# A change to a kernel

A Trainium2 kernel in raw Bass. Each change is traced through the code before it is run; then its result is given, and at the end why.

## The inputs

From the reference program:

~~~python
D_MODEL = 1024
BATCH = 1
SEQ = 512
DEPTH = 1
HEAD_DIM = 64
NSA_HEADS = 8
NSA_KV = 2
NSA_REP = NSA_HEADS // NSA_KV
RWKV_HEADS = 8
NSA_WIDTH = NSA_HEADS * HEAD_DIM
RWKV_WIDTH = RWKV_HEADS * HEAD_DIM
MIX_WIDTH = NSA_WIDTH + RWKV_WIDTH
KV_WIDTH = NSA_KV * HEAD_DIM
ROPE_DIM = HEAD_DIM // 4
ROPE_THETA = 500000.0
CMP_BLOCK = 32
CMP_STRIDE = 16
CMP_HIDDEN = 256
SEL_BLOCK = 64
SEL_TOPK = 8
WINDOW = 512
Q_BLOCK = 128
DECAY_RANK = 64
ICLR_RANK = 64
RWKV_SHIFT_WIDTH = 3 * RWKV_WIDTH + DECAY_RANK + ICLR_RANK
IN_SIZES = (NSA_WIDTH, KV_WIDTH, KV_WIDTH, KV_WIDTH, KV_WIDTH, KV_WIDTH, KV_WIDTH,
            3 * NSA_HEADS, NSA_WIDTH, RWKV_SHIFT_WIDTH, RWKV_WIDTH)
IN_WIDTH = sum(IN_SIZES)
SCALE = HEAD_DIM ** -0.5
RMS_EPS = 1e-6
GN_EPS = 64e-5
NEG_INF = -1e30
FORCE_BONUS = 1e3
DEPTH_2 = 2
CHUNK = 64
N_MIXERS = 2
MEM_LEN = 256
MEM_WIDTH = D_MODEL // 4
MEM_HEADS = 4
MEM_HEAD_DIM = MEM_WIDTH // MEM_HEADS
TOKEN_WIDTH = D_MODEL - MEM_WIDTH
GLA_HEADS = 4
def setup_inputs(seed=0):
    out = dict(first_inputs(seed))
    for name, value in second_inputs(seed + 1).items():
        if name != "x":
            out[name + "_2"] = value
    return out
def setup_inputs(seed=0):
    import zlib
    import numpy as np
    out = dict(_drawn_inputs(seed))
    spreads = {}
    factors = {'cmp_pos_k': 8.0,
     'decay_up': 8.0,
     'k_k': 3.784,
     'gn_b': 2.672,
     'mem_norm_2': 8.0,
     'gla_gate_b_2': 3.416,
     'gla_out_norm_2': 13.524,
     'mem_qk_norm_2': 8.0,
     'conv_b_2': 2.84}
    for name, (base, spread) in spreads.items():
        noise = np.random.default_rng([zlib.crc32(name.encode()), seed]).standard_normal(out[name].shape)
        drawn = base * np.exp(spread * noise) if base else spread * noise
        out[name] = __import__('jax').numpy.asarray(drawn.astype(out[name].dtype))
    for name, factor in factors.items():
        out[name] = (out[name] * factor).astype(out[name].dtype)
    return out
~~~

## The kernel

This version passes the check below. Parts that the changes do not touch are left out, as marked.

~~~python
import math
from contextlib import ExitStack
from dataclasses import dataclass
import numpy as np
import concourse.bass as bass
from concourse import mybir
F32 = mybir.dt.float32
F32R = mybir.dt.float32r
ACT = mybir.ActivationFunctionType
ALU = mybir.AluOpType
AX = mybir.AxisListType
P = 128
T = 512
TT = T // P
D = 1024
KD = D // P
SLAB = 256
HD = 64
# ... lines 19 to 21 left out
O_Q, O_KC, O_VC, O_KS, O_VS, O_KW, O_VW = 0, 512, 640, 768, 896, 1024, 1152
O_GL = 1280
O_GN = O_GL + 24
O_RW = O_GN + 512
O_GR = O_RW + 1664
CMP_N, CMP_H, CMP_B, CMP_S = 31, 256, 32, 16
CH = 64
# ... lines 29 to 31 left out
MEM = 256
TW = 768
DH = 6
GH, GK, GV = 4, 96, 192
# ... lines 36 to 50 left out
    def sb(self, name, shape, dt=F32):
        return self.stack.enter_context(self.nc.sbuf_tensor(f"{self.tag}_{name}", shape, dt))
    def ps(self, name, shape):
        return self.stack.enter_context(self.nc.psum_tensor(f"{self.tag}_p_{name}", shape, F32))
    def sems(self, *names):
        got = [self.nc.alloc_semaphore(f"{self.tag}_{n}") for n in names]
        self.stack.callback(SPENT.extend, got)
        return got
class Shelf:
    def __init__(self, nc, tag, at):
        self.nc, self.tag, self.at = nc, tag, at
    def sb(self, name, shape, dt=F32):
        self.at = -(-self.at // 32) * 32
        t = self.nc.alloc_sbuf_tensor_at(f"{self.tag}_{name}", shape, dt, offset=self.at)
        self.at += 4 * math.prod(shape[1:])
        assert self.at <= TOP, (self.tag, name, self.at)
        return t
    def over(self, tag, at):
        return Shelf(self.nc, tag, at)
def sems(nc, tag, *names):
    got = [nc.alloc_semaphore(f"{tag}_{n}") for n in names]
    SPENT.extend(got)
    return got
# ... lines 74 to 81 left out
    for what in plan:
# ... lines 83 to 87 left out
    for what in plan:
# ... lines 89 to 92 left out
class Ring:
# ... lines 94 to 100 left out
    def add(self, w):
        first = len(self.tiles)
# ... lines 103 to 136 left out
class Gained:
    signals = ("sq", "nhi", "nlo", "sum", "ss", "ln", "rstd", "ct", "col")
    def __init__(self, nc, signals, i, k, x, gain, hi, lo, sq, sm, rstd, bank, s_x, x_at, s_free, free_at, col=None,
                 col_bank=None, cols=0, direct=False):
        self.direct = direct
        self.nc, self.i, self.k, self.x, self.gain, self.hi, self.lo = nc, i, k, x, gain, hi, lo
        self.sq, self.sm, self.rstd, self.bank = sq, sm, rstd, bank
# ... lines 144 to 149 left out
    def pair(self, j):
# ... lines 151 to 153 left out
    def scalar(self, act):
# ... lines 155 to 169 left out
        nc.scalar.activation(self.rstd[:, :], self.bank[:, :], ACT.Ln, scale=1.0 / D,
                             bias=self.k["eps"][:, 0:1]).then_inc(self.s_ln, 1)
# ... lines 172 to 221 left out
    def __init__(self, nc, s_stop, i, ring, n0, tiles, banks, src, order, ready, x, outs, s_x, done=0):
        self.done = done
        self.nc, self.ring, self.n0, self.tiles, self.banks = nc, ring, n0, tiles, banks
        self.src, self.order, self.ready, self.x, self.outs, self.s_x = src, order, ready, x, outs, s_x
# ... lines 226 to 291 left out
        for kk in range(4):
# ... lines 293 to 302 left out
class PassedRows:
    def __init__(self, nc, s_stop, i, ring, n0, banks, src, order, ready, x, s_x, free):
        self.nc, self.ring, self.n0, self.banks, self.src, self.order = nc, ring, n0, banks, src, order
        self.ready, self.x, self.s_x, self.s_stop, self.stop0, self.free = ready, x, s_x, s_stop, 3 * i, free
    def one(self, pe, half, pos, kk, b):
        mm = product(self.nc, self.banks[half][b][:, :], self.ring.outputs(self.n0 + pos, kk % 2, b), self.src(self.order[kk]),
                     kk == 0, kk == KD - 1)
# ... lines 310 to 313 left out
    def whole(self, pe, half, pos, i, first=None):
        pe.wait_ge(self.ring.s_lo, self.n0 + pos + 1)
        for kk in (2 * i, 2 * i + 1):
# ... lines 317 to 342 left out
    def steps(self):
        at = {0: 3, 4: 4, 8: 5, 12: 6, 22: 7, 23: 8, 24: 9, 28: 10}
# ... lines 345 to 388 left out
class FeedForward:
# ... lines 390 to 392 left out
        self.m_hi, self.m_lo = shelf.sb("mhi", [P, FT, T], F32R), shelf.sb("mlo", [P, FT, T], F32R)
        self.taps, self.free = taps, None
        self.cv, self.sg, self.m = shelf.sb("cv", [P, 2, T]), shelf.sb("sg", [P, T]), shelf.sb("m", [P, T])
        (self.i_tp, self.s_sc, self.s_c0, self.s_c1, self.s_cv, self.s_sg, self.s_m, self.s_mh, self.s_ml) = signals
# ... lines 397 to 446 left out
    def conv(self, dve, j):
# ... lines 448 to 463 left out
        for b in (1, 0):
            dve.wait_ge(self.s_c1, 2 * (self.t0 + j) + 2 - b)
            ins = nc.vector.scalar_tensor_tensor(out=self.cv[:, b, 2:T], in0=acc[b][:, 0:T - 2], scalar=tap(4 * b),
# ... lines 467 to 492 left out
    def scalar(self, act):
# ... lines 494 to 496 left out
        for j in range(FT):
# ... lines 498 to 501 left out
            for b in (1, 0):
                act.wait_ge(self.s_sc, 2 * (self.t0 + j) + 2 - b)
                nc.scalar.activation(self.cv[:, b, :], acc[b][:, :], ACT.Identity, scale=self.taps[:, j, 4 * b + 2:4 * b + 3],
                                     bias=self.taps[:, j, 4 * b + 3:4 * b + 4]).then_inc(self.s_c0, 1)
# ... lines 506 to 534 left out
CT_G, CT_Q, CT_KC, CT_VC, CT_KS, CT_KW, CT_GN, CT_TILES = 0, 4, 8, 9, 10, 11, 12, 16
HALVES = [slice(64 * q, 64 * q + 64) for q in range(2)]
class LayerOneMemory:
    def __init__(self, nc, c, spare):
        a, b, top = c.ring_at, c.hi_at, c.sq_at
        self.other = [t[:, :, :].rearrange("p a c -> p (a c)") for t in spare]
        at = lambda tag, where, name, shape: Shelf(nc, f"l1{tag}", where).sb(name, shape)
        self.ct = at("c", top, "ct", [P, CT_TILES, T])
        self.sq, self.eg = at("q", top, "sq", [P, 2, T]), at("e", top, "eg", [P, 4, T])
        self.sw = at("w", top + 2048 * CT_GN, "sw", [P, TT, 512])
        self.vt = at("c", top + 32768, "vt", [P, TT, 256])
# ... lines 546 to 548 left out
        self.kv = at("k", r + 2048 * RT_WA, "kv", [P, 4, NCH, CH])
# ... lines 550 to 560 left out
        self.t1, self.t2 = at("n", x, "t1", [P, 2, T]), at("n", x + 4096, "t2", [P, 2, T])
        self.pr = at("n", x, "pr", [P, 4, T])
        self.plain = at("n", x, "plain", [P, CMP_H])
# ... lines 564 to 566 left out
        self.amx, self.ars, self.g_end = s.sb("amx", [P, 64]), s.sb("ars", [P, 64]), s.sb("gend", [P, 4, NCH])
        self.mean, self.var = s.sb("mean", [P, 32]), s.sb("var", [P, 32])
        self.abk = at("b", b, "abk", [P, 4, 4, NCH, CH])
# ... lines 570 to 576 stand in the diff
        self.mb = at("a", s.at, "mb", [P, 2, NCH, CH])
        self.s, self.s1, self.tmp = s.sb("s", [P, 2, 4, CH]), s.sb("s1", [P, 4, CH]), s.sb("tmp", [P, 4, CH])
        self.gt, self.gates = s.sb("gt", [24, T]), s.sb("gates", [P, TT, 24])
# ... lines 580 to 586 stand in the diff
        self.w2, self.hid = s.sb("w2", [P, 2, 2, P]), s.sb("hid", [P, 2, 2, 2 * CMP_N])
        self.swap, self.vc = s.sb("swap", [P, P]), s.sb("vc", [P, 2, HD])
        self.xp = at("x", a + 36864, "xp", [P, 2, HD, CMP_B // 2])
# ... lines 590 to 605 stand in the diff
        self.i_cos, self.i_sin, self.i_swap, self.i_pos, self.i_w2, self.i_ma, self.i_mm = sems(
            nc, "nsa", "icos", "isin", "iswap", "ipos", "iw2", "ima", "imm")
        self.i_other = sems(nc, "nsa", "iother0", "iother1")
# ... lines 609 to 620 stand in the diff
        sp.dma_start(m.pos[:, :, :], k["cmp_pos"]).then_inc(self.i_pos, 16)
        sp.wait_ge(*self.compressed)
        for kv, t0 in ((0, CT_KC), (1, CT_VC)):
            sp.dma_start(m.other[kv][0:64, :], m.ct[64:128, t0, :]).then_inc(self.i_other[kv], 16)
            sp.dma_start(m.other[kv][64:128, :], m.ct[0:64, t0, :]).then_inc(self.i_other[kv], 16)
# ... lines 626 to 631 left out
        for kv, i in ((0, 0), (1, 0), (0, 1), (1, 1), (0, 2), (1, 2), (0, 3)):
# ... lines 633 to 637 left out
    def load(self, sp, kv, i):
        c = slice(4 * i, 4 * i + 4)
        sp.dma_start(self.weights_of(kv, i), self.k["w1v" if kv else "w1k"][:, c, :]).then_inc(self.i_w1[i], 16)
# ... lines 641 to 644 left out
        for what, n, i in self.order:
# ... lines 646 to 651 left out
        for what, n, i in self.order:
# ... lines 653 to 666 left out
    def tensor(self, pe):
        nc, m, k, b = self.nc, self.m, self.k, self.b
        for what, n, i in self.order:
# ... lines 670 to 685 left out
                    mm = nc.tensor.transpose(b[3][:, 24 * t:24 * t + 24], m.gt[:, t * P:t * P + P], k["ident"][0:24, 0:24])
# ... lines 687 to 695 left out
            if what == "keys":
                pe.wait_ge(self.s_hid, 1)
                pe.wait_ge(self.s_t2, 1)
# ... lines 699 to 702 left out
                mm.then_inc(self.s_kv, 1)
            if what == "values":
# ... lines 705 to 712 left out
                mm.then_inc(self.s_kv, 1)
            if what == "scores" and n == 0:
                pe.wait_ge(self.s_kc, 1)
                pe.wait_ge(self.s_hid, 1)
                for h in range(4):
                    for t in range(TT):
                        c = (4 * h + t) * 32
                        for q, rows in enumerate(HALVES):
                            mm = nc.tensor.matmul(b[q][:, c:c + CMP_N], lhsT=m.ct[rows, CT_Q + h, t * P:t * P + P],
# ... lines 722 to 751 stand in the diff
        if i == 0:
            pe.wait_ge(*self.projected)
            pe.wait_ge(self.s_xp, 8)
            pe.wait_ge(self.s_pad, 1)
        pe.wait_ge(self.i_w1[i], 32)
        for j in range(4 * i, 4 * i + 4):
            for kv, rows in enumerate(HALVES):
# ... lines 759 to 800 stand in the diff
                nc.scalar.activation(m.gt[:, :], m.rt[0:24, RT_GL, :], ACT.Sigmoid).then_inc(self.s_gs, 1)
                nc.scalar.activation(m.ct[:, CT_GN:CT_GN + 4, :], m.ct[:, CT_GN:CT_GN + 4, :], ACT.Silu).then_inc(self.s_sg, 1)
            if what == "plain":
                act.wait_ge(self.s_h, 4)
                act.wait_ge(self.s_rot, 2)
                nc.scalar.activation(m.plain[:, :], b[0][:, 0:CMP_H], ACT.Copy).then_inc(self.s_plain, 1)
            if what == "lift":
                act.wait_ge(self.s_ht, 1)
                nc.scalar.activation(m.hid[:, :, :, :].rearrange("p v a c -> p a v c"),
                                     b[0][:, CMP_H:2 * CMP_H].rearrange("p (a v c) -> p a v c", a=2, v=2)[:, :, :, 0:2 * CMP_N],
                                     ACT.Silu).then_inc(self.s_hid, 1)
            if what == "softmax":
# ... lines 813 to 832 stand in the diff
                                     ).then_inc(self.s_pt, 1)
# ... lines 834 to 840 stand in the diff
        for what, n, i in self.order:
            if what == "rope":
                self.rope(dve, n)
            if what == "gates":
                dve.wait_ge(self.s_gt, 1)
                dve.wait_ge(self.i_mm, 16)
                self.nc.vector.tensor_copy(self.m.gates[:, :, :], self.b[3][:, 0:96].rearrange("p (t c) -> p t c", t=TT)
                                           ).then_inc(self.s_gate, 1)
                dve.wait_ge(self.s_gate, 1)
                first = self.m.gates[:, :, 0:24:3]
# ... lines 851 to 854 left out
            if what == "keys":
                dve.wait_ge(self.s_zero, 2)
                dve.wait_ge(self.s_kv, 1)
                self.nc.vector.tensor_copy(self.m.kc[:, :], self.b[2][:, 0:2 * CMP_N]).then_inc(self.s_kc, 1)
            if what == "values":
                dve.wait_ge(self.s_kv, 2)
                for j in range(4):
                    r = slice(32 * j, 32 * j + CMP_N)
                    ins = self.nc.vector.tensor_copy(self.m.vc[r, :, :],
                                                     self.b[3][r, 0:P].rearrange("p (g d) -> p g d", g=2))
                ins.then_inc(self.s_kc, 1)
            if what == "scores":
# ... lines 867 to 886 stand in the diff
        if n == 0:
            dve.wait_ge(self.i_sin, 16)
        if n >= 2:
            dve.wait_ge(self.s_rot, n - 1)
        self.nc.vector.tensor_tensor(self.m.t2[:, n % 2, :], self.b[2 + n % 2][:, :], self.m.sin[:, :], ALU.mult
                                     ).then_inc(self.s_t2, 1)
    def rotate(self, pool, n):
        nc, m, x = self.nc, self.m, self.m.ct[:, self.jobs[n], :]
# ... lines 895 to 901 left out
        nc.gpsimd.tensor_tensor(m.t1[:, n % 2, :], x, m.cos[:, :], ALU.mult).then_inc(self.s_t1, 1)
        pool.wait_ge(self.s_t1, n + 1)
        pool.wait_ge(self.s_t2, n + 1)
        nc.gpsimd.tensor_tensor(x, m.t1[:, n % 2, :], m.t2[:, n % 2, :], ALU.add).then_inc(self.s_rot, 1)
    def inputs(self, dve, cross):
# ... lines 907 to 910 left out
        for kv in range(2):
            if cross:
                dve.wait_ge(self.i_other[kv], 32)
            for half, rows in enumerate(HALVES):
# ... lines 915 to 917 left out
                self.nc.vector.tensor_tensor(
                    m.xp[rows, kv, CMP_N * g:CMP_N * g + CMP_N, :], ap,
                    m.pos[rows, kv, :].unsqueeze(1).broadcast_to([64, CMP_N, CMP_B // 2]), ALU.add).then_inc(self.s_xp, 1)
    def masked(self, dve, half):
        nc, m, C = self.nc, self.m, CMP_N
        if half == 0:
            dve.wait_ge(self.i_ma, 16)
        dve.wait_ge(self.s_cs, 1)
        c = slice(16 * half, 16 * half + 16)
        s3 = m.sc[:, c, 0:C]
        nc.vector.tensor_tensor(s3.rearrange("p (h t) c -> p h t c", h=4),
                                self.b[half][:, :].rearrange("p (h t c) -> p h t c", h=4, t=TT)[:, :, :, 0:C],
                                m.mask_add[:, :, 0:C].unsqueeze(1).broadcast_to([P, 4, TT, C]), ALU.add).then_inc(self.s_d, 1)
        dve.wait_ge(self.s_d, 2 * half + 1)
        nc.vector.tensor_reduce(m.mx[:, c], s3, AX.X, ALU.max).then_inc(self.s_mx, 1)
        dve.wait_ge(self.s_mx, half + 1)
        nc.vector.tensor_tensor(s3, s3, m.mx[:, c].unsqueeze(2).broadcast_to([P, 16, C]), ALU.subtract).then_inc(self.s_d, 1)
    def softmax(self, dve):
        nc, m, C = self.nc, self.m, CMP_N
        dve.wait_ge(self.s_e, 1)
        nc.vector.tensor_reduce(m.rs[:, :], m.sc[:, :, 0:C], AX.X, ALU.add).then_inc(self.s_n, 1)
        dve.wait_ge(self.s_n, 1)
        nc.vector.reciprocal(m.rs[:, :], m.rs[:, :]).then_inc(self.s_n, 1)
        dve.wait_ge(self.s_n, 2)
        dve.wait_ge(self.s_gate, 2)
        for q in range(2):
            r3 = m.rs[:, 16 * q:16 * q + 16].rearrange("p (h t) -> p h t", h=4)
# ... lines 945 to 977 stand in the diff
    order += [("key", 0, 0), ("key", 1, 0), ("decay", 0, 0), ("key", 2, 0), ("decay", 1, 0), ("key", 3, 0), ("decay", 2, 0),
              ("decay", 3, 0)]
    features = len(order)
    order += [("turn", i, 0) for i in range(8)]
    early = len(order)
    order += [("pair", n, 0) for n in range(8)]
    order += [("turn", i, 0) for i in range(8, 12)] + [("gate", 0, 0)] + [("pair", n, 0) for n in range(8, 16)]
    for n in range(20):
        order += [("level", n, 0)] + [("merge", n - 1, 0)] * (5 <= n <= 16) + [("step", n - 18, 0)] * (n >= 18)
# ... lines 987 to 997 left out
    def __init__(self, nc, k, m, col, banks, hi, lo, sparse, s_in, projected):
        self.nc, self.k, self.m, self.col, self.b, self.hi, self.lo, self.sparse = nc, k, m, col, banks, hi, lo, sparse
        self.s_in, self.projected = s_in, projected
        self.i_lora, self.i_w0, self.i_ds, self.i_sm = sems(nc, "rf", "ilora", "iw0", "ids", "ism")
        (self.s_d, self.s_mix, self.s_th, self.s_w, self.s_sw, self.s_a, self.s_aa, self.s_sq, self.s_ss, self.s_max, self.s_ln,
         self.s_en, self.s_key, self.s_rk, self.s_g, self.s_eg, self.s_bs, self.s_fin, self.s_wb) = sems(
            nc, "rf", "d", "mix", "th", "w", "sw", "a", "aa", "sq", "ss", "max", "ln", "en", "key", "rk", "g", "eg",
            "bs", "fin", "wb")
        self.s_pa, self.s_pm = sems(nc, "rc", "pa", "pm")
# ... lines 1007 to 1009 left out
         self.s_y, self.s_yc) = sems(nc, "rs", "pre", "prec", "as", "rhs", "pu", "u", "ds", "s1", "tmp", "st", "y", "yc")
# ... lines 1011 to 1019 left out
        for what, n, i in self.order:
# ... lines 1021 to 1027 left out
        for what, n, i in self.order:
# ... lines 1029 to 1057 left out
        for what, n, i in self.order:
# ... lines 1059 to 1077 left out
                nc.tensor.matmul(b[n % 2][:, :], lhsT=k["heads"][:, :], rhs=m.eg[:, n, :], start=True, stop=True
                                 ).then_inc(self.s_ss, 1)
# ... lines 1080 to 1094 left out
                nc.tensor.matmul(b[n % 2][:, :], lhsT=k["heads"][:, :], rhs=m.bonus[:, n, :], start=True, stop=True
                                 ).then_inc(self.s_bs, 1)
# ... lines 1097 to 1157 left out
    def turn(self, pe, n):
# ... lines 1159 to 1169 left out
    def pair(self, pe, n):
# ... lines 1171 to 1177 left out
        for c in range(4):
            cs = slice((c0 + c) * CH, (c0 + c + 1) * CH)
# ... lines 1180 to 1220 left out
    def step(self, pe, n):
# ... lines 1222 to 1248 left out
        for what, n, i in self.order:
# ... lines 1250 to 1345 left out
    def vector(self, dve):
        nc, m, b = self.nc, self.m, self.b
        for what, n, i in self.order:
            if what == "low":
                self.shift(dve, 0)
            if what == "decays":
# ... lines 1352 to 1354 left out
                nc.vector.tensor_tensor(m.sw[:, n, :], b[n % 2][:, :], m.w0[:, :], ALU.add).then_inc(self.s_wb, 1)
# ... lines 1356 to 1381 left out
                if n < 4:
                    self.update(dve, n)
            if what == "step" and n:
# ... lines 1385 to 1391 stand in the diff
                if n == 7:
                    nc.vector.memset(m.s[:, 0, :, :], 0.0).then_inc(self.s_st, 1)
                    dve.wait_ge(self.s_prec, 8)
            if what == "as":
                dve.wait_ge(self.s_as, n + 1)
                nc.vector.tensor_tensor(m.rhs[:, n % 2, :, :], b[0][:, 0:4 * CH].rearrange("p (i t) -> p i t", t=CH),
                                        m.av[:, :, n, :], ALU.add).then_inc(self.s_rhs, 1)
            if what == "ds" and n < NCH - 1:
# ... lines 1400 to 1407 left out
                nc.vector.tensor_tensor(m.s[:, (n + 1) % 2, :, :], m.tmp[:, :, :],
                                        m.g_end[:, :, n].unsqueeze(2).broadcast_to([P, 4, CH]), ALU.mult).then_inc(self.s_st, 1)
            if what == "gain":
                if n == 0:
                    dve.wait_ge(self.s_sg, 1)
# ... lines 1413 to 1457 left out
        r, kk, key = m.rt[:, RT_R + j, :], m.rt[:, RT_KK + j, :], m.rt[:, RT_K + j, :]
# ... lines 1459 to 1523 left out
class MemoryNorm:
# ... lines 1525 to 1533 left out
    def pair(self, j):
# ... lines 1535 to 1598 left out
class MemoryAgain:
# ... lines 1600 to 1603 left out
    def pair(self, j):
# ... lines 1605 to 1640 left out
class JoinedNorm:
# ... lines 1642 to 1644 left out
        self.nc, self.k, self.x, self.final, self.gain, self.both = nc, k, x, final, gain, both
        self.hi, self.lo, self.sq, self.rows, self.r1, self.rstd, self.banks = hi, lo, sq, rows, r1, rstd, banks
# ... lines 1647 to 1651 left out
    def pair(self, j):
# ... lines 1653 to 1675 left out
        nc.scalar.activation(self.rows, self.rows, ACT.Exp, scale=-0.5).then_inc(self.s_row, 1)
# ... lines 1677 to 1753 left out
        (self.i_t, self.i_b, self.i_l, self.s_b, self.s_row, self.s_d, self.s_pl, self.s_e, self.s_end, self.s_flat) = sems(
            nc, tag, "it", "ib", "il", "b", "row", "d", "pl", "e", "end", "flat")
# ... lines 1756 to 1830 left out
    def __init__(self, nc, tag, k, tiles, gain, s_in, at, s_g, sq, bank, bank_free, sq_free=None, gains=None):
        self.sq_free, self.gains = sq_free, gains
        self.nc, self.k, self.tiles, self.gain, self.s_in, self.at, self.s_g = nc, k, tiles, gain, s_in, at, s_g
        self.sq, self.bank, self.bank_free = sq, bank, bank_free
# ... lines 1835 to 1845 left out
        nc.scalar.activation(flat, flat, ACT.Exp, scale=-0.5).then_inc(self.s_r, 1)
# ... lines 1847 to 1851 left out
        self.nc.tensor.matmul(self.bank[:, :], lhsT=self.k["heads"][:, :], rhs=self.sq[:, :, :].rearrange("p j t -> p (j t)"),
                              start=True, stop=True).then_inc(self.s_ss, 1)
# ... lines 1854 to 1872 left out
class MemoryAttention:
    steps = [(p, t) for p in range(2) for t in range(TT)]
# ... lines 1875 to 1880 left out
        self.sq, self.pr, self.pt, self.hi, self.lo = sq, pr, pt, hi, lo
        self.b_s, self.b_t, self.b_o = banks[0:2], banks[2], banks[3]
        self.om, self.rq = om_shelf.sb("om", [P, TT, 4, HD]), shelf.sb("rqm", [P, 16])
        self.mx, self.nb, self.rs = (shelf.sb(n, [P, 8, 2]) for n in ("mxm", "nbm", "rsm"))
# ... lines 1885 to 1888 left out
        nc, N = self.nc, len(self.steps)
# ... lines 1890 to 1922 left out
        nc, N, k = self.nc, len(self.steps), self.k
# ... lines 1924 to 1930 left out
                mm = nc.tensor.matmul(self.b_o[:, c:c + 2], lhsT=self.sq[:, j, t * P:t * P + P], rhs=k["heads"][:, 0:P:HD],
                                      start=True, stop=True)
# ... lines 1933 to 1979 left out
        nc, N = self.nc, len(self.steps)
# ... lines 1981 to 2018 left out
    units = [(h, t) for h in range(DH) for t in range(TT)]
    order = [("squares", 0), ("query", 0), ("roots", 0)]
# ... lines 2021 to 2036 left out
        self.vt, self.s_v, self.v_at, self.bias, self.strip, self.lam = vt, s_v, v_at, bias, strip, lam
        self.sq, self.sc, self.pt, self.o, self.hi, self.lo = sq, sc, pt, o, hi, lo
        self.b_s, self.b_t, self.b_o = banks[0:2], banks[2], banks[3]
        self.gains, self.out_gain = gains, out_gain
        N = len(self.units)
        self.rq = shelf.sb("rq", [P, 3, 8])
        self.mx, self.rs, self.f = (shelf.sb(n, [P, N, 2]) for n in ("mx", "rs", "f"))
# ... lines 2044 to 2078 left out
        nc, N = self.nc, len(self.units)
        for what, n in self.order[a:b]:
# ... lines 2081 to 2434 left out
class GatedLinear:
# ... lines 2436 to 2686 left out
    def pick(self, dve, h):
# ... lines 2688 to 2699 left out
        ends = self.eg[:, h % 2, :].rearrange("p (c t) -> p c t", t=CH)[:, :, CH - 1]
# ... lines 2701 to 2703 left out
    def step(self, dve, h, i):
        nc = self.nc
        ends = self.eg[:, h % 2, :].rearrange("p (c t) -> p c t", t=CH)
        for c in range(2 * i, min(2 * i + 2, NCH - 1)):
            kv = (self.Y, self.Z)[c % 2][0:GK, 0:GV]
# ... lines 2709 to 2772 left out
class Layer:
# ... lines 2774 to 2782 left out
    def tensor(self, pe):
        proj = self.proj
        def first(pe, b):
# ... lines 2786 to 2812 left out
class PassedLayer:
# ... lines 2814 to 2822 left out
    def tensor(self, pe):
        proj = self.proj
        def first(pe, b):
# ... lines 2826 to 2893 left out
def second_layer(u, kt1, vt1):
# ... lines 2895 to 2906 left out
    qk, vt, strip = s.sb("qk", [P, 3, 2, T]), s.sb("vt", [P, TT, TW]), s.sb("strip", [P, 3, T])
# ... lines 2908 to 2910 left out
    sc, pad = s.sb("sc", [P, 3, 2, T]), s.sb("pad", [P, 64])
    pt_at = s.at
    pt = s.sb("pt", [P, 2, T])
# ... lines 2914 to 2916 left out
    pr = Shelf(nc, "pr", o_at).sb("x", [P, 3, 2, MEM])
# ... lines 2918 to 2921 left out
    first = u.output(0, None, lambda kk: (c.hi[:, kk, :], c.lo[:, kk, :]), list(range(KD)), lambda pe, kk: None, (S, D4))
# ... lines 2923 to 2926 left out
    bias = Bias(nc, "bias", k, Shelf(nc, "bi", sc_at), strip, lam, S[0:2], S[3][:, 296:298],
# ... lines 2928 to 2995 left out
def third_layer(u, low, kt1, vt1, at_k1, at_v1):
# ... lines 2997 to 3000 left out
    qk, vt = s.sb("qk", [P, 2 * GH, T]), s.sb("vt", [P, TT, TW])
    over = Shelf(nc, "l3s", s.at)
    mem = Shelf(nc, "l3m", s.at)
    mq, pr, pt = mem.sb("mq", [P, 2, T]), mem.sb("pr", [P, 3, 2, MEM]), mem.sb("pt", [P, 2, T])
# ... lines 3005 to 3014 left out
    def pair(h):
        return [qk[:, h, :], qk[:, GH + h, :]]
    def values(n, i):
# ... lines 3018 to 3087 left out
class Constants:
# ... lines 3089 to 3093 left out
    def first(self, sp, ring):
# ... lines 3095 to 3102 left out
    def vector(self, dve):
        self.nc.vector.memset(self.k["ones"][:, :], 1.0)
        for i, v in enumerate((EPS, GN_EPS, 16 * math.log(2.0), 1.0)):
            ins = self.nc.vector.memset(self.k["eps"][:, i:i + 1], v)
# ... lines 3107 to 3116 left out
def first_layer(nc, k, a, col, cols, x, c, m, banks):
# ... lines 3118 to 3136 left out
    values = proj.tokens(n, norm, 0, TT, m.vt[:, :, :], (norm.s_col, 1, m.col))
# ... lines 3138 to 3144 left out
    sparse = Sparse(nc, k, m, D4, c.hi, c.lo, projected, (proj.s_eva, values))
    recurrent = Recurrent(nc, k, m, c1, S, c.hi, c.lo, sparse, proj.s_evd, projected)
    sparse.slot_free, sparse.compressed = (ring.s_mm, over + 6), (proj.s_evd, compressed)
    sparse.scan_done, sparse.mixed = (recurrent.s_pre, 8), (recurrent.s_fin, 4)
# ... lines 3149 to 3152 left out
    first = ([0] + [1] * 4) * recurrent.early
    chunks, tail, keys = recurrent.early, recurrent.tail, sparse.order.index(("keys", 0, 0))
    split = recurrent.order.index(("pair", 8, 0))
# ... lines 3156 to 3162 stand in the diff
            ring.limit = over + 8
            constants.first(sp, ring)
            ring.load(sp, 2)
            constants.later(sp)
            recurrent.begin(sp)
            weave(first, proj.sync(sp), ticks(recurrent.sync(sp), recurrent.early))
            sparse.begin(sp)
# ... lines 3170 to 3176 stand in the diff
        @block.tensor
        def _(pe):
            constants.tensor(pe)
            one, dense = recurrent.tensor(pe), proj.tensor(pe)
            laid(opening, dense, ticks(norm.tensor(pe), norm.n))
            constants.matrices(pe)
            weave(first, dense, ticks(one, recurrent.early))
            laid(second + stats, one, sparse.tensor(pe))
# ... lines 3185 to 3251 left out
def shape_constants():
# ... lines 3253 to 3255 left out
    pair = np.kron(np.eye(2, dtype=f), np.ones((HD, HD), f))
# ... lines 3257 to 3312 left out
def rows(w, order):
    n = len(order) // 2
    v = w.reshape(-1, P, 2, 512)[order].reshape(n, 2, P, 2, 512).transpose(3, 0, 2, 1, 4)
    return np.ascontiguousarray(v).reshape(2 * n, P, TILE)
def lay_out(a):
# ... lines 3318 to 3321 left out
    w = a["w_in"][0]
    rw = lambda i: r(O_RW + 512 * i, O_RW + 512 * i + 512)
# ... lines 3324 to 3332 stand in the diff
        x["w2" + s] = np.concatenate([w2, w2], 2)
    x["cmp_pos"] = np.stack([a["cmp_pos_" + s][0].reshape(CMP_B // 2, P).T for s in "kv"], 1)
# ... lines 3335 to 3338 left out
    two = lambda v: np.concatenate([v, v])[:, None]
# ... lines 3340 to 3354 left out
    head = lambda b, h: [r(b + GK * h, b + GK * h + GK), r(2 * kq + 2 * TW, 2 * kq + 2 * TW + 16) if b + h == 0 else z(16), z(16)]
    both = lambda h: head(0, h) + head(kq, h)
    gate = lambda j: [r(2 * kq + TW + P * j, 2 * kq + TW + P * j + P)]
# ... lines 3358 to 3385 left out
~~~

## The check

Each version is built for the chip and then run in the instruction-level simulator with its race detector on. The run must end, and the outputs must be finite and agree with the reference within bounds. A version can fail by a data race, a semaphore race, a deadlock, NaN or inf, wrong values, a read of memory that it has not written, or a refusal by the build. The simulator fills memory that was never written with NaN and refuses most reads of bytes that still belong to an earlier tile. The race detector takes semaphore waits and drains, with what follows from them, as order. Queue order serves between TensorE's matmuls and transposes, except in the row-tile case below; on another engine it does not order a compute instruction's write after an earlier compute instruction's read, whatever the distance. It also counts as data races, when nothing orders them, two engines on one PSUM bank and 32-partition quadrant, reads included; two matmuls from different row tiles of one tiling mode into one bank and quadrant; and two Pool instructions in which different Q7 cores both read or both write the same 16 partitions, the cores being counted from each operand's start partition. A wait on an engine's compute instruction covers its earlier compute instructions. Most reads of SBUF or PSUM bytes last written under another tensor's name are refused, padding included.

## Change 1, to the kernel above

~~~diff
--- before.py
+++ after.py
@@ -570,7 +570,8 @@
         self.w1k = at("n", b + 16384, "w1", [P, 4, 4, CMP_H])
         s = Shelf(nc, "l1a", a)
         self.av = at("a", a, "av", [P, 4, NCH, CH])
-        self.sc, self.pt = s.sb("sc", [P, 32, 32]), s.sb("pt", [P, 8, P])
+        self.sc, self.pt = s.sb("sc", [P, 32, 32]), at("a", a + 20480, "pt", [P, 8, P])
+        s.at += 4096
         self.w1v = [at("v", where, f"w1v{i}", [P, 4, CMP_H]) for i, where in enumerate((a + 20480, a + 24576, a + 4096))]
         self.apt = at("n", s.at, "apt", [P, 2, T])
         s.at += 4 * 2 * T
@@ -580,7 +581,8 @@
         self.mask_add, self.mask = s.sb("maskadd", [P, TT, 32]), s.sb("mask", [P, TT, 32])
         self.mx, self.rs = s.sb("mx", [P, 32]), s.sb("rs", [P, 32])
         self.kc = s.sb("kc", [P, 2 * CMP_N])
-        self.o = at("o", a + 20480, "o", [P, TT, 8, HD])
+        more = at("o", a + 24576, "pr", [P, 2, T])
+        self.p = [self.pr[:, i, :] for i in range(4)] + [more[:, i, :] for i in range(2)] + self.other
         s = Shelf(nc, "l1d", a + 28672)
         self.g = at("g", s.at, "g", [P, 2, NCH, CH])
         self.rhs, self.u = s.sb("rhs", [P, 2, 4, CH]), s.sb("u", [P, 2, 4, CH])
@@ -590,16 +592,30 @@
         self.z, self.y = at("z", a + 36864, "z", [P, 4, NCH, CH]), at("y", a + 36864, "y", [P, 4, NCH, CH])
     def kr(self, rows, i, cs):
         return self.rt[rows, i:i + 5:4, cs]
+def attention_ticks():
+    groups = [(s, t, kind) for s, ts in ((0, (0, 1, 2, 3)), (1, (2, 3, 1, 0))) for t in ts for kind in range(2)]
+    steps = [(g, j) for g, (s, t, kind) in enumerate(groups) for j in range(t + 1)]
+    ends = [max(m for m, (of, j) in enumerate(steps) if of == g) for g in range(len(groups))]
+    scored, turned, tick = [], [], 0
+    while len(turned) < len(steps):
+        pair, step = len(scored), len(turned)
+        if pair < 2 * len(groups) and (pair < 4 or len(turned) > ends[pair // 2 - 2]):
+            scored.append(tick)
+        g = steps[step][0]
+        if 2 * g + 1 < len(scored) and scored[2 * g + 1] + 2 <= tick:
+            turned.append(tick)
+        tick += 1
+    return groups, steps, scored, turned, tick + 1
 class Sparse:
     jobs = [CT_KS, CT_KW, CT_Q, CT_Q + 1, CT_Q + 2, CT_Q + 3]
     order = [("inputs", 0, 0), ("inputs", 1, 0), ("hidden", 0, 0), ("rope", 0, 0), ("hidden", 0, 1), ("rope", 1, 0)]
     order += [("hidden", 0, 2), ("gates", 0, 0), ("hidden", 0, 3), ("plain", 0, 0), ("lift", 0, 0), ("keys", 0, 0)]
     order += [("values", 0, 0), ("scores", 0, 0), ("scores", 1, 0), ("rope", 2, 0), ("softmax", 0, 0),
-              ("rope", 3, 0), ("turn", 0, 0), ("rope", 4, 0), ("turn", 1, 0), ("rope", 5, 0), ("read", 0, 0), ("read", 1, 0)]
-    order += [("unit", n, 0) for n in range(67)]
+              ("rope", 3, 0), ("turn", 0, 0), ("rope", 4, 0), ("turn", 1, 0), ("rope", 5, 0)]
+    groups, steps, scored, turned, ticks = attention_ticks()
+    order += [("unit", n, 0) for n in range(ticks)]
     order += [("mix", j, 0) for j in range(4)]
     n = len(order)
-    units = [(h, t, b) for pair in range(4) for t in range(TT) for b in range(2) for h in (pair, pair + 4)]
     def __init__(self, nc, k, m, banks, hi, lo, projected, values):
         self.nc, self.k, self.m, self.b, self.hi, self.lo = nc, k, m, banks, hi, lo
         self.projected, self.values = projected, values
@@ -609,12 +625,11 @@
         self.i_w1 = sems(nc, "nsa", "iw10", "iw11", "iw12", "iw13")
         self.s_pad, = sems(nc, "nsa", "pad")
         (self.s_sw, self.s_t1, self.s_t2, self.s_rot, self.s_gs, self.s_gt, self.s_gate, self.s_xp, self.s_h, self.s_plain, self.s_ht, self.s_hid,
-         self.s_kv, self.s_kc, self.s_zero, self.s_cs, self.s_d, self.s_mx, self.s_e, self.s_n, self.s_tr, self.s_pt, self.s_co,
-         self.s_o) = sems(nc, "nsa", "sw", "t1", "t2", "rot", "gs", "gt", "gate", "xp", "h", "plain", "ht", "hid", "kv", "kc", "zero", "cs",
-                          "d", "mx", "e", "n", "tr", "pt", "co", "o")
-        (self.s_as, self.s_am, self.s_amx, self.s_ae, self.s_at, self.s_apt, self.s_ao, self.s_ar, self.s_ac, self.s_sg,
-         self.s_mt, self.s_m, self.s_mhi, self.s_mlo) = sems(
-            nc, "att", "s", "m", "mx", "e", "t", "pt", "o", "r", "c", "sg", "mt", "mm", "mhi", "mlo")
+         self.s_kv, self.s_kc, self.s_zero, self.s_cs, self.s_d, self.s_mx, self.s_e, self.s_n, self.s_tr, self.s_pt) = sems(nc, "nsa", "sw", "t1", "t2", "rot", "gs", "gt", "gate", "xp", "h", "plain", "ht", "hid", "kv", "kc", "zero", "cs",
+                          "d", "mx", "e", "n", "tr", "pt")
+        (self.s_as, self.s_am, self.s_amx, self.s_ae, self.s_at, self.s_apt, self.s_ao, self.s_ar, self.s_ap, self.s_sg,
+         self.s_m, self.s_mhi, self.s_mlo) = sems(
+            nc, "att", "s", "m", "mx", "e", "t", "pt", "o", "r", "p", "sg", "mm", "mhi", "mlo")
         self.scan_done = self.mixed = None
     def begin(self, sp):
         m, k = self.m, self.k
@@ -722,30 +737,14 @@
                                                   rhs=m.kc[rows, q * CMP_N:q * CMP_N + CMP_N], start=True, stop=True)
                 mm.then_inc(self.s_cs, 1)
             if what == "turn":
-                pe.wait_ge(self.s_e, 1)
+                pe.wait_ge(self.s_n, 5)
                 pe.wait_ge(self.s_t2, 3 + n)
                 for h in range(4 * n, 4 * n + 4):
                     mm = nc.tensor.transpose(b[2 + n][:, (h % 4) * P:(h % 4) * P + P],
                                              m.sc[:, 4 * h:4 * h + 4, :].rearrange("p t c -> p (t c)"), k["ident"][:, :])
                 mm.then_inc(self.s_tr, 1)
-            if what == "read" and n == 0:
-                pe.wait_ge(self.s_pt, 2)
-                pe.wait_ge(self.s_t2, 6)
-                for h in range(8):
-                    for t in range(TT):
-                        rows = slice(32 * t, 32 * t + 32)
-                        mm = nc.tensor.matmul(b[t][:, HD * h:HD * h + HD], lhsT=m.pt[rows, h, :], rhs=m.vc[rows, h // 4, :],
-                                              start=True, stop=True)
-                mm.then_inc(self.s_o, 1)
             if what == "unit":
                 self.unit(pe, n)
-            if what == "mix":
-                if n == 0:
-                    pe.wait_ge(self.s_ac, 64)
-                for t in range(TT):
-                    mm = nc.tensor.transpose(b[n][:, t * P:t * P + P],
-                                             m.o[:, t, 2 * n:2 * n + 2, :].rearrange("p h d -> p (h d)"), k["ident"][:, :])
-                mm.then_inc(self.s_mt, 1)
             yield
     def hidden(self, pe, i):
         m = self.m
@@ -759,42 +758,63 @@
                 mm = self.nc.tensor.matmul(self.b[0][rows, 0:CMP_H], lhsT=m.xp[:, kv, :, j], rhs=self.weights_of(kv, i)[:, j % 4, :],
                                            start=(j == 0), stop=(j == CMP_B // 2 - 1))
         mm.then_inc(self.s_h, 1)
+    def at(self, ticks, n):
+        return ticks.index(n) if n in ticks else None
     def unit(self, pe, n):
-        nc, m, b, N = self.nc, self.m, self.b, 64
-        if n < N and n % 2 == 0:
-            h, t, kind = self.units[n]
-            if n == 0:
+        nc, m, b = self.nc, self.m, self.b
+        i = self.at(self.scored, n)
+        if i is not None:
+            s, t, kind = self.groups[i // 2]
+            if i == 0:
                 pe.wait_ge(self.s_rot, 6)
-                pe.wait_ge(*self.values)
-                pe.wait_ge(self.s_co, 4)
+                pe.wait_ge(self.s_d, 4)
             else:
-                pe.wait_ge(self.s_ae, n)
+                pe.wait_ge(self.s_ae, 2 * i)
             for q, rows in enumerate(HALVES):
-                mm = nc.tensor.matmul(b[q][:, 0:P * (t + 1)], lhsT=m.ct[rows, CT_Q + h, t * P:t * P + P],
+                mm = nc.tensor.matmul(b[q][:, 0:P * (t + 1)], lhsT=m.ct[rows, CT_Q + 2 * s + i % 2, t * P:t * P + P],
                                       rhs=m.ct[rows, CT_KW if kind else CT_KS, 0:P * (t + 1)], start=True, stop=True)
             mm.then_inc(self.s_as, 1)
-        u = n - 2
-        if 0 <= u < N:
-            h, t, kind = self.units[u]
-            pe.wait_ge(self.s_ae, u + 1)
-            if u >= 1:
+        u = self.at(self.turned, n)
+        if u is not None:
+            g, j = self.steps[u]
+            if u == 0:
+                pe.wait_ge(self.s_t2, 5)
+                pe.wait_ge(self.s_pt, 1)
+            else:
                 pe.wait_ge(self.s_apt, u)
-            for j in range(t + 1):
-                mm = nc.tensor.transpose(b[2][:, P * j:P * j + P], m.pr[:, u % 4, P * j:P * j + P], self.k["ident"][:, :])
+            if j == 0:
+                pe.wait_ge(self.s_ap, 2 * g + 2)
+            for q in range(2):
+                for h in range(2):
+                    c = 2 * P * q + P * h
+                    mm = nc.tensor.transpose(b[2][:, c:c + P], m.p[4 * (g % 2) + 2 * h + q][:, P * j:P * j + P],
+                                             self.k["ident"][:, :])
             mm.then_inc(self.s_at, 1)
-        u = n - 3
-        if 0 <= u < N:
-            h, t, kind = self.units[u]
+        u = self.at(self.turned, n - 1)
+        if u is not None:
+            g, j = self.steps[u]
+            s, t, kind = self.groups[g]
+            o = b[3][:, 2 * P * (g // 2 % 2):2 * P * (g // 2 % 2) + 2 * P]
+            if u == 0:
+                pe.wait_ge(self.s_t2, 6)
+                pe.wait_ge(self.s_pt, 2)
+                pe.wait_ge(self.s_kc, 2)
+                pe.wait_ge(*self.values)
+            if j + kind == 0:
+                if g >= 4:
+                    pe.wait_ge(self.s_m, g // 2 - 1)
+                cmp = slice(32 * t, 32 * t + 32)
+                for q, rows in enumerate(HALVES):
+                    nc.tensor.matmul(o[rows, :], lhsT=m.vc[cmp, q, :], rhs=m.pt[cmp, 4 * q + 2 * s:4 * q + 2 * s + 2, :],
+                                     start=True, stop=False, skip_group_check=True)
             pe.wait_ge(self.s_apt, u + 1)
-            if u >= 1:
-                pe.wait_ge(self.s_ac, u)
-            at = 128 * kind + HD * (h // 4)
-            for j in range(t + 1):
-                mm = nc.tensor.matmul(b[3][:, 0:HD], lhsT=m.apt[:, u % 2, P * j:P * j + P], rhs=m.vt[:, j, at:at + HD],
-                                      start=(j == 0), stop=(j == t))
+            for q, rows in enumerate(HALVES):
+                at = P * kind + HD * q
+                mm = nc.tensor.matmul(o[rows, :], lhsT=m.vt[:, j, at:at + HD], rhs=m.apt[:, u % 2, 2 * P * q:2 * P * q + 2 * P],
+                                      start=False, stop=(kind == 1 and j == t), skip_group_check=True)
             mm.then_inc(self.s_ao, 1)
     def scalar(self, act):
-        nc, m, b, N = self.nc, self.m, self.b, 64
+        nc, m, b = self.nc, self.m, self.b
         for what, n, i in self.order:
             if what == "gates":
                 act.wait_ge(*self.projected)
@@ -813,20 +833,23 @@
                 act.wait_ge(self.s_d, 4)
                 nc.scalar.activation(m.sc[:, :, 0:CMP_N], m.sc[:, :, 0:CMP_N], ACT.Exp).then_inc(self.s_e, 1)
             if what == "unit":
-                u = n - 2
-                if 0 <= u < N:
-                    w = P * (self.units[u][1] + 1)
+                u = self.at(self.turned, n)
+                if u is not None:
                     act.wait_ge(self.s_at, u + 1)
                     if u >= 2:
                         act.wait_ge(self.s_ao, u - 1)
-                    nc.scalar.activation(m.apt[:, u % 2, 0:w], b[2][:, 0:w], ACT.Copy).then_inc(self.s_apt, 1)
-                if n < N:
-                    w = P * (self.units[n][1] + 1)
-                    act.wait_ge(self.s_amx, n // 2 + 1)
-                    if n >= 4:
-                        act.wait_ge(self.s_at, n - 3)
-                    nc.scalar.activation(m.pr[:, n % 4, 0:w], b[n % 2][:, 0:w], ACT.Exp, bias=m.amx[:, n:n + 1],
-                                         accum_out=m.ars[:, n:n + 1]).then_inc(self.s_ae, 1)
+                    nc.scalar.activation(m.apt[:, u % 2, :], b[2][:, :], ACT.Copy).then_inc(self.s_apt, 1)
+                i = self.at(self.scored, n)
+                if i is not None:
+                    g, h = i // 2, i % 2
+                    w = P * (self.groups[g][1] + 1)
+                    act.wait_ge(self.s_amx, i + 1)
+                    if h == 0 and g >= 2:
+                        act.wait_ge(self.s_at, sum(of < g - 1 for of, j in self.steps))
+                    for q in range(2):
+                        nc.scalar.activation(m.p[4 * (g % 2) + 2 * h + q][:, 0:w], b[q][:, 0:w], ACT.Exp,
+                                             bias=m.amx[:, 2 * i + q:2 * i + q + 1],
+                                             accum_out=m.ars[:, 2 * i + q:2 * i + q + 1]).then_inc(self.s_ae, 1)
             if what == "turn":
                 act.wait_ge(self.s_tr, n + 1)
                 nc.scalar.activation(m.pt[:, 4 * n:4 * n + 4, :], self.b[2 + n][:, :].rearrange("p (h q) -> p h q", h=4), ACT.Copy
@@ -834,7 +857,7 @@
             if what == "mix":
                 if n == 0:
                     act.wait_ge(*self.scan_done)
-                act.wait_ge(self.s_m, n + 1)
+                act.wait_ge(self.s_m, 4 * (n // 2) + 4)
                 nc.scalar.activation(self.hi[:, n, :], m.ct[:, CT_GN + n, :], ACT.Copy).then_inc(self.s_mhi, 1)
             yield
     def vector(self, dve):
@@ -867,20 +890,8 @@
                 self.masked(dve, n)
             if what == "softmax":
                 self.softmax(dve)
-            if what == "read":
-                dve.wait_ge(self.s_o, 1)
-                for t in range(2 * n, 2 * n + 2):
-                    self.nc.vector.tensor_tensor(
-                        self.m.o[:, t, :, :], self.b[t][:, :].rearrange("p (h d) -> p h d", d=HD),
-                        self.m.rs[:, :].rearrange("p (h t) -> p h t", t=TT)[:, :, t].unsqueeze(2).broadcast_to([P, 8, HD]),
-                        ALU.mult).then_inc(self.s_co, 1)
             if what == "unit":
                 self.weights(dve, n)
-            if what == "mix":
-                dve.wait_ge(self.s_mt, n + 1)
-                dve.wait_ge(self.s_sg, 1)
-                g = self.m.ct[:, CT_GN + n, :]
-                self.nc.vector.tensor_tensor(g, self.b[n][:, :], g, ALU.mult).then_inc(self.s_m, 1)
             yield
     def rope(self, dve, n):
         dve.wait_ge(self.s_sw, n + 1)
@@ -945,33 +956,48 @@
             nc.vector.tensor_tensor(r3, r3, m.gates[:, :, :].rearrange("p t (q h b) -> p q h t b", q=2, b=3)[:, q, :, :, 0],
                                     ALU.mult).then_inc(self.s_n, 1)
         dve.wait_ge(self.s_n, 4)
+        nc.vector.tensor_tensor(m.sc[:, :, 0:C], m.sc[:, :, 0:C], m.rs[:, :].unsqueeze(2).broadcast_to([P, 32, C]), ALU.mult
+                                ).then_inc(self.s_n, 1)
     def weights(self, dve, n):
-        nc, m, b, N = self.nc, self.m, self.b, 64
-        if n < N and n % 2 == 0:
-            h, t, kind = self.units[n]
-            dve.wait_ge(self.s_as, n // 2 + 1)
+        nc, m, b = self.nc, self.m, self.b
+        i = self.at(self.scored, n)
+        if i is not None:
+            s, t, kind = self.groups[i // 2]
+            dve.wait_ge(self.s_as, i + 1)
             for q in range(2):
                 d = b[q][:, P * t:P * t + P]
                 nc.vector.tensor_tensor(d, d, self.k["causal"][:, :], ALU.add).then_inc(self.s_am, 1)
             for q in range(2):
-                dve.wait_ge(self.s_am, n + q + 1)
-                ins = nc.vector.tensor_reduce(m.amx[:, n + q:n + q + 1], b[q][:, 0:P * (t + 1)], AX.X, ALU.max, negate=True)
+                dve.wait_ge(self.s_am, 2 * i + q + 1)
+                ins = nc.vector.tensor_reduce(m.amx[:, 2 * i + q:2 * i + q + 1], b[q][:, 0:P * (t + 1)], AX.X, ALU.max,
+                                              negate=True)
             ins.then_inc(self.s_amx, 1)
-        u = n - 3
-        if 0 <= u < N:
-            h, t, kind = self.units[u]
-            if u % 2 == 0:
-                dve.wait_ge(self.s_ae, u + 2)
-                nc.vector.reciprocal(m.ars[:, u:u + 2], m.ars[:, u:u + 2]).then_inc(self.s_ar, 1)
-                dve.wait_ge(self.s_ar, u + 1)
-                nc.vector.tensor_tensor(m.ars[:, u:u + 2], m.ars[:, u:u + 2],
-                                        m.gates[:, t, 3 * h + 1 + kind:3 * h + 14 + kind:12], ALU.mult).then_inc(self.s_ar, 1)
-                dve.wait_ge(self.s_ar, u + 2)
-            dve.wait_ge(self.s_ao, u + 1)
-            if kind:
-                dve.wait_ge(self.s_ac, u - 1)
-            nc.vector.scalar_tensor_tensor(out=m.o[:, t, h, :], in0=b[3][:, 0:HD], scalar=m.ars[:, u:u + 1],
-                                           in1=m.o[:, t, h, :], op0=ALU.mult, op1=ALU.add).then_inc(self.s_ac, 1)
+        i = self.at(self.scored, n - 1)
+        if i is not None:
+            g, h = i // 2, i % 2
+            s, t, kind = self.groups[g]
+            head, sums = 2 * s + h, m.ars[:, 2 * i:2 * i + 2]
+            dve.wait_ge(self.s_ae, 2 * i + 2)
+            nc.vector.reciprocal(sums, sums).then_inc(self.s_ar, 1)
+            dve.wait_ge(self.s_ar, 2 * i + 1)
+            nc.vector.tensor_tensor(sums, sums, m.gates[:, t, 3 * head + 1 + kind:3 * head + 14 + kind:12], ALU.mult
+                                    ).then_inc(self.s_ar, 1)
+            dve.wait_ge(self.s_ar, 2 * i + 2)
+            for q in range(2):
+                p = m.p[4 * (g % 2) + 2 * h + q][:, 0:P * (t + 1)]
+                ins = nc.vector.tensor_scalar(p, p, m.ars[:, 2 * i + q:2 * i + q + 1], None, ALU.mult)
+            ins.then_inc(self.s_ap, 1)
+        u = self.at(self.turned, n - 1)
+        if u is not None:
+            g, j = self.steps[u]
+            s, t, kind = self.groups[g]
+            if kind == 1 and j == t:
+                if g == 1:
+                    dve.wait_ge(self.s_sg, 1)
+                dve.wait_ge(self.s_ao, u + 1)
+                out = m.ct[:, CT_GN + 2 * s:CT_GN + 2 * s + 2, t * P:t * P + P]
+                o = b[3][:, 2 * P * (g // 2 % 2):2 * P * (g // 2 % 2) + 2 * P]
+                nc.vector.tensor_tensor(out, o.rearrange("p (h q) -> p h q", h=2), out, ALU.mult).then_inc(self.s_m, 1)
 class Recurrent:
     order = [("low", 0, 0)] + [("decays", i, 0) for i in range(4)] + [("rates", i, 0) for i in range(4)]
     order += [("squares", i, 0) for i in range(4)] + [("root", 0, 0)]
@@ -1385,7 +1411,7 @@
                 self.gather(dve, n - 1)
             if what == "pre":
                 if n == 0:
-                    dve.wait_ge(self.sparse.s_co, 4)
+                    dve.wait_ge(self.sparse.s_pt, 2)
                 dve.wait_ge(self.s_pre, n + 1)
                 nc.vector.tensor_copy((m.av if n < 4 else m.kv)[:, n % 4, :, :],
                                       b[n % 2][:, :].rearrange("p (c t) -> p c t", t=CH)).then_inc(self.s_prec, 1)
@@ -3156,7 +3182,7 @@
     second = spread(split - chunks, keys) + spread(tail - split, sparse.n - keys)
     stats, finish = [1] * (recurrent.last - tail), [0, 1] * 4
     head = Head(nc, ring, over + 8, D4, lambda kk: (c.hi[:, kk, :], c.lo[:, kk, :]),
-                lambda pe, kk: pe.wait_ge(sparse.s_mlo, kk + 1), (sparse.s_m, 4))
+                lambda pe, kk: pe.wait_ge(sparse.s_mlo, kk + 1), (sparse.s_m, 8))
     with nc.Block() as block:
         @block.sync
         def _(sp):
@@ -3170,7 +3196,7 @@
             for _ in sparse.sync(sp):
                 pass
             ring.limit = over + 16
-            sp.wait_ge(sparse.s_ac, 64)
+            sp.wait_ge(sparse.s_m, 8)
             ring.load(sp, over + 8)
             sp.wait_ge(recurrent.s_rhs, NCH)
             ring.load(sp, over + 8 + 4)
@@ -3324,9 +3350,11 @@
     first = [r(O_RW + 1536, O_RW + 1664), rw(1), rw(0), rw(2), r(O_GL, O_GL + 24), z(P - 24)]
     first += [r(o, o + KV_W) for o in (O_KC, O_VC, O_KS, O_KW)]
     first += [r(O_Q + HD * (i + 4 * g), O_Q + HD * (i + 4 * g) + HD) for i in range(4) for g in range(2)]
-    first += [r(O_VS, O_VS + 128), r(O_VW, O_VW + 128), r(O_GR, O_GR + 512), r(O_GN, O_GN + 512)]
+    first += [r(O_VS, O_VS + 128), r(O_VW, O_VW + 128), r(O_GR, O_GR + 512)]
+    first += [r(O_GN + HD * (i + 4 * g), O_GN + HD * (i + 4 * g) + HD) for i in range(4) for g in range(2)]
     x["w_in1"] = tiles(w, np.concatenate(first))
-    x["w_out1"] = rows(a["w_out"][0], list(range(KD)))
+    heads = [r(HD * (i + 4 * g), HD * (i + 4 * g) + HD) for i in range(4) for g in range(2)]
+    x["w_out1"] = rows(a["w_out"][0][np.concatenate(heads + [r(512, a["w_out"][0].shape[0])])], list(range(KD)))
     for s in "kv":
         x["w1" + s] = a["cmp_w1_" + s][0].reshape(CMP_B // 2, P, CMP_H).transpose(1, 0, 2)
         w2 = a["cmp_w2_" + s][0].reshape(2, P, HD).transpose(1, 0, 2)
~~~

### Trace

1. The hunks in order.
- Allocation: `pt` moves to a+20480 (4096 B) and `s.at += 4096` keeps what follows in place. `o` is dropped. `more` sits at a+24576, and `m.p` lists eight [P,512] buffers.
- `attention_ticks` sets a new schedule; "read" items and `units` go.
- Semaphores `s_co`, `s_o`, `s_ac`, `s_mt` go and `s_ap` comes.
- Tensor: "turn" waits `s_n` 5. `unit` scores into b[0]/b[1], transposes into b[2], and accumulates 256-column outputs in b[3].
- Scalar: `apt` copies, exps into `m.p`, and the mix wait.
- Vector: `sc` is scaled by `rs`, then sums, scaling of `p`, and a gated output into `ct`.
- Recurrent `pre` waits `s_pt` 2. Head and ring wait `s_m` 8. `w_in1` and `w_out1` are permuted.

2. Allocation. `av` covers a..a+8192 and overlaps `sc` (a..a+4096). Does the first `av` write come after the last `sc` read? `dve.wait_ge(self.sparse.s_pt, 2)` follows both ACT copies, each behind `s_tr`, so the transposes of `sc` are done, and `pt` no longer lies there. `pt` and `more` take 20480..24576 and 24576..28672, just under `l1d` at a+28672. The `w1v` pieces there are last read by `hidden`, before the turns and units. Closed.

3. `m.p`. Index `4*(g%2)+2h+q` runs 0..7: four slices of `pr`, two of `more`, two of `other`. Bytes 0:w are written by Exp under the same object that the transposes read, and j ≤ t stays within w. `pr` lies over `t1`/`t2`, and score 0 waits `s_rot` 6, past the last rope add. The end of life of the `spare` tiles is in lines left out.

4. Schedule by hand. The groups have 1,1,2,2,3,3,4,4,3,3,4,4,2,2,1,1 steps, 40 in all. Pairs 0..3 score at ticks 0..3. Step 0 turns at 3. Pairs 4, 5, 6, 7 score at 4, 5, 6, 7. Step 1 turns at 5, step 2 at 7, step 3 at 8. Pairs 8, 9, 10, 11 score at 9, 10, 11, 12; steps 4, 5 turn at 9, 10 and steps 6, 7, 8 at 12, 13, 14. Pairs 12, 13 score at 15, 16, and steps 9, 10, 11 turn at 15, 16, 17. Pair 14 scores and step 12 turns at 18.

5. Deadlock? `s_ap` for pair 2g+1 comes in DVE tick scored+1, and the transpose tick is at least scored+2. Exp for group g waits for the transposes of groups up to g-2, and `scored` is appended only once those have turned in an earlier tick. The `apt` copy of u waits `s_ao` u-1, issued at turned[u-2]+1, no later than turned[u]-1. The counts are 2 `s_ae`, 2 `s_ar`, 1 `s_ap` per pair and 8 `s_m`. No cycle appears.

6. Values. Output column block h and partition half q hold head 2s+h+4q. `pt[cmp, 4*q+2*s...]`, the `apt` columns 2Pq+Ph, the gate slice from 3*head with step 12, and both weight permutations agree with this. `rs` is indexed 4*head+t, as `sc` is. "turn" now follows the fifth `s_n`, so the compressed part carries its gate; the other two carry theirs through `ars`.

7. Accumulation bits in b[3]. The compressed matmul has start=True and clears the whole bank over its quadrants, the other column half included. Is a sum still open there? Outputs run one after another on PE, and the previous one has issued its last matmul. The Trainium skill's PSUM page says that only bits are cleared, not data, so the finished sum stays readable. Closed for values.

8. Row tiles. The compressed matmul uses 32 rows at 32t, and the next output uses another 32-row tile in the same quadrants. Between them PE waits on `s_apt`, which ACT raises after a later PE transpose's `s_at`, so the earlier matmul is complete. The K=128 matmuls between are not of the same tiling mode. Closed.

9. Bank b[3] across PE and DVE. DVE reads output p-1 with `o = b[3][:, 2 * P * (g // 2 % 2):...]`, and PE starts output p in the other 256 columns. One [P,512] fp32 tile is 2 KiB, one bank, and both accesses cover all four quadrants. The Trainium skill's PSUM page says that disjoint columns of one bank still collide, and the check counts it. Is PE made to wait for that read? The guard is `if g >= 4: pe.wait_ge(self.s_m, g // 2 - 1)`. For g=2 there is none. For g=6 it asks for 2, so outputs 0 and 1 are read, and output 2 is not covered.

10. Could another wait cover it? Output 0: step 1 turns at 5, and DVE reads at the end of its tick 6, after `s_ao` 2. PE writes output 1's compressed part in tick 8.
- Tick 7 score 7 waits `s_ae` 14: exp of pair 6, whose `s_amx` is raised in DVE tick 6 ahead of the read.
- Tick 7 transposes wait `s_ap` 6: pair 5, DVE tick 6, middle block, again ahead of the read.
- Tick 8 transposes wait `s_apt` 3: an ACT copy whose earlier ACT work reaches only pair 6's `s_amx`.

None comes after the read.

11. A tighter boundary: output 2 ends with step 11, turned at 17, and DVE reads at the end of tick 18. Output 3's compressed matmul is in PE tick 19, with `s_m` ≥ 2. Score 15 waits for pair 14's exp (`s_amx` in tick 18, before the read), and the transposes wait `s_apt` 13. Nothing covers it. In the old code `pe.wait_ge(self.s_ac, u)` covered the whole previous read of b[3].

12. Could recurrent work woven between ticks supply the order? It would need, at each of the seven boundaries, a PE wait that leads back, directly or through another engine, to a DVE instruction queued after that read. Those lines and the exact weave are left out, and no printed line gives such an order.

13. Remaining banks. Score 0 waits `s_d` 4, past the last DVE read of b[0]/b[1]. The first transpose waits `s_t2` 5 and `s_pt` 1 for b[2]. The first output waits `s_t2` 6 and `s_pt` 2 for b[3]. Later b[0]/b[1] scores wait for both exps. `apt` alternates behind `s_ao`. Mix waits 4 or 8 on `s_m`. Closed.

14. Ranking. Step 9 stays open: two column halves of one bank treated as two buffers, with the `s_m` wait one output short. Accidental order from the woven recurrent items, and code not shown, are the doubts. The forecast is a PSUM bank race on b[3] between the compressed matmul of one output and the DVE read of the one before it.

Verdict before the run: it fails with a data race (chance of passing: 21 in 100).

### Result

The version failed with a data race.

~~~text
PsumBankConflict: PSUM bank conflict (core 0): PE WRITE(all_p_bank3) and the earlier DVE READ(all_p_bank3) both use PSUM bank 3, partitions 0-31, and nothing orders them: the earlier instruction is DVE instruction #359 and engine PE is only synchronized with DVE instructions through #358.
Prior Instruction I-4557 : DVE TensorTensor wait:S[att_o]>=12 out=[dt.float32@l1c_ct_59_set+6400:[[8192, 128], [512, 2], [1, 128]]] in=[dt.float32@all_p_bank3_set:[[512, 128], [1, 256]], dt.float32@l1c_ct_59_set+6400:[[8192, 128], [512, 2], [1, 128]]] op=AluOpType.mult  update:S[att_mm]++1
Current Instruction I-2718 :  PE Matmult wait:S[att_mm]>=2 out=[dt.float32@all_p_bank3_set+256:[[512, 64], [1, 256]]] in=[dt.float32@l1a_pt_91_set+98304:[[1024, 32], [1, 256]], dt.float32@l1d_vc_114_set+12288:[[128, 32], [1, 64]]] start_tensor_calc=True stop_tensor_calc=False tile_size=(32, 64) tile_position=(96, 0) 
~~~

## Trying a fix

Step 9 found this fault, and step 11 its boundary: DVE #359, which waits `att_o` 12, reads output 2 while PE's compressed matmul for group 6 writes from column 256 of `all_p_bank3` behind `att_mm` 2. The count must be the output index, `g // 2`, from group 2 on.

~~~diff
--- before.py
+++ after.py
@@ -802,6 +802,6 @@
                 pe.wait_ge(*self.values)
             if j + kind == 0:
-                if g >= 4:
-                    pe.wait_ge(self.s_m, g // 2 - 1)
+                if g >= 2:
+                    pe.wait_ge(self.s_m, g // 2)
                 cmp = slice(32 * t, 32 * t + 32)
                 for q, rows in enumerate(HALVES):
~~~

Output p now starts after p gated reads, so no output's first matmul meets the previous read of bank 3, at any of the seven boundaries. The read sits in DVE tick turned+1 and the matmul at the earliest in PE tick turned+2, and the read needs only `s_ao` and scores from earlier PE items, so no cycle appears. What remains is a second fault hidden behind this one, in the left-out weave or the new overlays; a pass is likely. Chance of passing: 84 in 100.

The patched version passed the check.

The pass confirms the count: each of the seven later outputs now waits for the previous read of bank 3. This is real order and cures the fault; the patched version was not run on a chip. It gives up the overlap of that read with the next output's first matmul. The forecast's "needs only `s_ao` and scores" is false: output 0's read also waits `s_sg`, and DVE waits `s_ae` ahead of reads.

## Why change 1 failed

The deciding rule is bank times quadrant, not address. The check states it, and the Trainium skill's PSUM page says that disjoint columns of one bank still collide. Before the change, `pe.wait_ge(self.s_ac, u)` held each write for the previous read. On a chip an overlap would raise `PSUM_COLLISION` and can give the reader wrong data; whether the two overlap in time is not run.

The trace in hindsight. The trace's forecast was right, and steps 9 and 11 decided it; step 11 named the very pair in the message.

Step 12 rested on left-out lines, the recurrent weave; the result settles that nothing there orders this pair. The message names the boundary from output 2 to 3, not the earlier one of step 10. Whether woven waits happened to order the earlier boundaries is not shown. Step 3 left the end of life of the `spare` tiles open; the patched version keeps those lines and was not refused.

To carry over. When one PSUM bank is split into column halves for double buffering, check that each first write into either half is ordered, by a wait or a chain of waits, after the other half's last engine read as well wherever the two share a 32-partition quadrant, because the conflict is counted by bank and quadrant.
